# A change to a kernel

A Trainium2 kernel in raw Bass. Each change is traced through the code before it is run; then its result is given, and at the end why.

## The inputs

From the reference program:

~~~python
D_MODEL = 1024
BATCH = 1
SEQ = 1024
DEPTH = 2
GRID_W = 64
CTX_LEN = 256
N_MIXERS = 3
Q_BLOCK = 128
ROPE_THETA = 10000.0
NORM_EPS = 1e-6
GQA_HEAD_DIM = 128
GQA_HEADS = D_MODEL // GQA_HEAD_DIM
GQA_KV_HEADS = GQA_HEADS // 4
GQA_GROUP = GQA_HEADS // GQA_KV_HEADS
GQA_WIDTH = GQA_HEADS * GQA_HEAD_DIM
GQA_KV_WIDTH = GQA_KV_HEADS * GQA_HEAD_DIM
GQA_PROJ = 2 * GQA_WIDTH + 2 * GQA_KV_WIDTH
NA_HEAD_DIM = 64
NA_HEADS = D_MODEL // NA_HEAD_DIM
NA_WIDTH = NA_HEADS * NA_HEAD_DIM
NA_KH = 8
NA_KW = 16
NA_PROJ = 4 * NA_WIDTH
MLA_HEADS = 8
MLA_Q_LORA = 512
MLA_KV_LORA = 256
MLA_NOPE = 128
MLA_ROPE = 64
MLA_V = 128
MLA_WIDTH = MLA_HEADS * MLA_V
MLA_PROJ = MLA_Q_LORA + MLA_KV_LORA + MLA_ROPE + MLA_WIDTH
kernel_name = 'hybrid_gqa_natten_mla_prefix_dit'
_drawn_inputs = setup_inputs
def setup_inputs(seed: int = 0) -> dict:
    key = jax.random.key(seed)
    ks = jax.random.split(key, 24)
    f32 = jnp.float32
    D = D_MODEL
    n_a = len(range(0, DEPTH, N_MIXERS))
    n_b = len(range(1, DEPTH, N_MIXERS))
    n_c = len(range(2, DEPTH, N_MIXERS))
    def dense(k, shape):
        return jax.random.normal(k, shape, f32) * shape[-2] ** -0.5
    def gain(k, shape):
        return 1.0 + 0.05 * jax.random.normal(k, shape, f32)
    return {
        'x': jax.random.normal(ks[0], (BATCH, SEQ, D), f32),
        'c': jax.random.normal(ks[1], (BATCH, D), f32),
        'ctx': jax.random.normal(ks[2], (BATCH, CTX_LEN, D), f32),
        'c_ctx': jax.random.normal(ks[3], (D,), f32),
        'mod_w': 0.5 * dense(ks[4], (DEPTH, D, 3 * D)),
        'mod_b': 0.01 * jax.random.normal(ks[5], (DEPTH, 3 * D), f32),
        'norm_g': gain(ks[6], (DEPTH, D)),
        'final_g': gain(ks[7], (D,)),
        'ga_w_in': dense(ks[8], (n_a, D, GQA_PROJ)),
        'ga_q_g': gain(ks[9], (n_a, GQA_HEAD_DIM)),
        'ga_k_g': gain(ks[10], (n_a, GQA_HEAD_DIM)),
        'ga_w_out': dense(ks[11], (n_a, GQA_WIDTH, D)),
        'na_w_in': dense(ks[12], (n_b, D, NA_PROJ)),
        'na_rpb': 0.1 * jax.random.normal(ks[13], (n_b, NA_HEADS, 2 * NA_KH - 1, 2 * NA_KW - 1), f32),
        'na_w_out': dense(ks[14], (n_b, NA_WIDTH, D)),
        'mla_w_in': dense(ks[15], (n_c, D, MLA_PROJ)),
        'mla_q_g': gain(ks[16], (n_c, MLA_Q_LORA)),
        'mla_kv_g': gain(ks[17], (n_c, MLA_KV_LORA)),
        'mla_w_uq': dense(ks[18], (n_c, MLA_Q_LORA, MLA_HEADS * (MLA_NOPE + MLA_ROPE))),
        'mla_w_ukv': dense(ks[19], (n_c, MLA_KV_LORA, MLA_HEADS * (MLA_NOPE + MLA_V))),
        'mla_w_out': dense(ks[20], (n_c, MLA_WIDTH, D)),
    }
def setup_inputs(seed=0):
    import zlib
    import numpy as np
    out = dict(_drawn_inputs(seed))
    spreads = {}
    factors = {'ctx': 3.382, 'mod_b': 8.0, 'norm_g': 8.0, 'ga_q_g': 8.0, 'ga_k_g': 8.0, 'na_rpb': 8.0}
    for name, (base, spread) in spreads.items():
        noise = np.random.default_rng([zlib.crc32(name.encode()), seed]).standard_normal(out[name].shape)
        drawn = base * np.exp(spread * noise) if base else spread * noise
        out[name] = __import__('jax').numpy.asarray(drawn.astype(out[name].dtype))
    for name, factor in factors.items():
        out[name] = (out[name] * factor).astype(out[name].dtype)
    return out
~~~

## The kernel

This version passes the check below. Parts that the changes do not touch are left out, as marked.

~~~python
from contextlib import ExitStack, contextmanager
import numpy as np
import concourse.bass as bass
from concourse import mybir
ALU = mybir.AluOpType
ACT = mybir.ActivationFunctionType
F32 = mybir.dt.float32
F32R = mybir.dt.float32r
I32 = mybir.dt.int32
AX = mybir.AxisListType.X
P = 128
D = 1024
KT = D // P
NCTX, NLAT = 256, 1024
T = NCTX + NLAT
TT = T // P
# ... lines 17 to 19 left out
THETA = 10000.0
HD = 128
QH, KVH = 8, 2
GROUP = QH // KVH
NH, ND = 16, 64
# ... lines 25 to 29 left out
STRIPS, HALVES = 4, 2
# ... lines 31 to 38 left out
PAIRS = NH // 2
UNITS = STRIPS * PAIRS
STEPS = 4 * UNITS
ALL_CHUNKS = [(0, NCTX), (NCTX, 512), (NCTX + 512, 512)]
LAT_CHUNKS = [(NCTX, 512), (NCTX + 512, 512)]
def rope_tables():
    nf = HD // 4
    inv = (np.float32(THETA) ** (-np.arange(nf, dtype=np.float32) / np.float32(nf))).astype(np.float32)
# ... lines 47 to 66 left out
class Core:
# ... lines 68 to 72 left out
    def sb(self, name, shape, dt=F32):
        size = int(np.prod(shape[1:])) * 4
        size = (size + 63) // 64 * 64
        for r in self.free:
            if r[0] + size <= r[1]:
                at = r[0]
                r[0] += size
                return self.nc.alloc_sbuf_tensor_at(name, shape, dt, offset=at)
        raise ValueError(f"{name}: {size} bytes in {self.free}")
    def ps(self, name, shape):
        return self.stack.enter_context(self.nc.psum_tensor(name, shape, F32))
    def sem(self, name):
        self.sems.append(self.nc.alloc_semaphore(name=name))
        return self.sems[-1]
    @contextmanager
    def block(self):
        with self.nc.Block() as block:
            old = self.old_sems
# ... lines 91 to 95 left out
        for sem in old:
# ... lines 97 to 107 left out
    def place(self, *ranges):
        keep = self.free
        self.free = [[self.BASE + int(a * 1024), self.BASE + int(b * 1024)] for a, b in ranges]
        yield
        self.free = keep
class NormSteps:
    PARTS = [(0, NCTX, 1), (NCTX, NLAT, 0)]
    def __init__(self, c, consts, l, xt, hi, lo, mod, sums, t_, rb):
        self.consts, self.l, self.xt, self.hi, self.lo, self.mod, self.sums = consts, l, xt, hi, lo, mod, sums
        self.t_, self.rb = t_, rb
        self.root, self.inv = c.sb(f"root{l}", [P, TT]), c.sb(f"inv{l}", [P, TT])
        self.summed, self.rooted, self.recd, self.spread = (
            c.sem(f"{x}{l}") for x in ("summed", "rooted", "recip_done", "inv_spread"))
# ... lines 121 to 128 left out
    def spread_inverses(self, pe):
        pe.wait_ge(self.recd, 1)
        for t in range(TT):
            at = t * P + (512 - NCTX if t >= CT else 0)
            last = pe.transpose(self.rb[:, at // 512, at % 512:at % 512 + P],
                                self.inv[:, t:t + 1].broadcast_to([P, P]), self.consts["ident"][:, :])
        last.then_inc(self.spread, 1)
# ... lines 136 to 160 left out
class FirstWeights:
# ... lines 162 to 169 left out
    def split(self, pool, half):
        raw, hi, lo = (b[:, :, half * P:(half + 1) * P] for b in self.wbuf)
# ... lines 172 to 178 left out
        self.io, self.consts, self.mod, self.cols, self.banks = io, consts, mod, cols, banks
        self.row, self.w, self.halves = rows, bufs, halves
        self.loaded = [c.sem(f"wside_loaded{tag}_{i}") for i in range(len(bufs))]
        self.mm, self.rows, self.turned, self.colsd, self.gains = (c.sem(f"{x}{tag}") for x in (
            "side_mm", "side_rows", "side_turned", "side_cols", "side_gains"))
    def load(self, sp, g):
        half, n = g % 2, len(self.w)
# ... lines 186 to 188 left out
        at = j * D + b * 512
# ... lines 190 to 192 left out
        u, half, n = g // 2, g % 2, len(self.w)
# ... lines 194 to 216 left out
        at = KT * j + 4 * b
# ... lines 218 to 230 left out
        self.io, self.mod, self.cols, self.banks, self.sums = io, mod, cols, banks, sums
        self.w, self.halves, self.consts = bufs, halves, consts
# ... lines 233 to 239 left out
        at = j * D + b * 512
# ... lines 241 to 243 left out
        u, half = g // 2, g % 2
# ... lines 245 to 262 left out
        bank = self.banks[u // 4]
# ... lines 264 to 274 left out
        at = KT * j + 4 * b
# ... lines 276 to 286 left out
def norm_and_first_projections(c, io, consts, xt, hi, lo, mod, cols, first, wbuf, qk, kd, khi, klo, vhi, vlo, inv, q_split, w):
    nc = c.nc
    ident, ones, cs = consts["ident"], consts["ones"], consts["silu_cols"]
    raw, whi, wlo = wbuf
    NQK, N = QH + KVH, QH + KVH + KT
    G0, V0 = (QH + KVH + KVH) * HD, (QH + KVH) * HD
    RING = 6
    with c.scope(AREA_SCRATCH):
# ... lines 295 to 328 left out
        selector, rows = consts["selector"], work[:, 0, 0:512]
# ... lines 330 to 334 left out
        gains, rooted, recd = c.sem("gain_ready"), c.sem("qk_rooted"), c.sem("qk_recip")
# ... lines 336 to 348 left out
        with c.block() as block:
            @block.sync
            def _(sp):
# ... lines 352 to 374 left out
                def swap(m):
                    if m < QH:
                        sp.wait_ge(summed, m + 1)
                    else:
                        sp.wait_ge(normed, 3 * (m - QH + 1))
                    for b in range(4):
                        f = b ^ 1
                        sp.dma_start(work[32 * b:32 * b + 32, m % 2, 0:NLAT],
                                     head(m)[32 * f:32 * f + 32, NCTX:]).then_inc(swapped[m % 2], 16)
# ... lines 384 to 705 left out
        at = k0 + shift - c + GRID_W - 1
# ... lines 707 to 715 left out
GQA_N = len(GQA_TILES)
GQA_GROUPS = GQA_N // 2
S_RING = 5
# ... lines 719 to 740 left out
def grouped_attention(c, io, consts, qk, khi, klo, vhi, vlo, inv_qk, q_split, wa, w_out):
# ... lines 742 to 746 left out
    with c.scope(AREA_H, (170, 171)):
# ... lines 748 to 754 left out
        inv = c.sb("inv_sums", [P, 256])
        mx, sums = c.sb("mx", [P, 5, 3]), c.sb("sums", [P, GQA_N, 3])
        top = c.sb("mx_raw", [P, 5])
        nm, tot, rec = c.sb("nm", [P, 5]), c.sb("tot", [P, GQA_N]), c.sb("rec", [P, GQA_N])
        S, TB, O = c.ps("S", [P, S_RING, 512]), c.ps("TB", [P, 2, 512]), c.ps("O", [P, 512])
# ... lines 760 to 762 left out
        totd, recd, gated, invd = c.sem("g_total"), c.sem("g_recip"), c.sem("g_gated"), c.sem("g_inv")
        td, hid, lod = c.sem("g_turned"), c.sem("g_pt_hi"), c.sem("g_pt_lo")
        pvd, od, gl = c.sem("g_pv"), c.sem("g_out"), c.sem("g_gate_in")
# ... lines 766 to 789 left out
        with c.block() as block:
# ... lines 791 to 811 left out
            def _(pe):
# ... lines 813 to 832 left out
                def product(h, kv, gr, second, k):
# ... lines 834 to 846 left out
                    hi, lo = (cthi, ctlo) if q >= 8 else (pthi[:, (q // 2) % 2, :, :], ptlo[:, (q // 2) % 2, :, :])
# ... lines 848 to 869 left out
            def _(dve):
# ... lines 871 to 888 left out
                def low(h, p, k):
# ... lines 890 to 892 left out
                    hi, lo = pt(p)
# ... lines 894 to 969 left out
            def _(pool):
                def q_low(h, piece, no):
                    a, n = piece
                    pool.wait_ge(q_hi, h * 3 + no + 1)
                    pool.tensor_tensor(qlo[:, a:a + n], qk[:, bass.ds(h, 1), a:a + n].rearrange("p a n -> p (a n)"),
                                       qhi[:, a:a + n], ALU.subtract).then_inc(q_lo, 1)
                def gate(h, gr):
# ... lines 977 to 981 left out
                    pool.tensor_tensor(o, o, g[:, tok:tok + 256], ALU.mult).then_inc(gated, 1)
# ... lines 983 to 996 left out
                def split_weights(k):
# ... lines 998 to 1000 left out
                    pool.tensor_tensor(wa_lo[:, k, :], wa_raw[:, k, :], wa_hi[:, k, :], ALU.subtract).then_inc(wald, 1)
# ... lines 1002 to 1022 left out
    before = sum(4 if kind == "k" else 2 for kind, _ in PAIRS2[:j])
# ... lines 1024 to 1031 left out
def out_and_second_projections(c, io, consts, mod, qk, hi, lo, wa, w1, keys, bias0, w_out, w, w_out1):
    nc = c.nc
    ORDER = [*range(CT, TT), *range(CT)]
    N = TT
# ... lines 1036 to 1044 left out
    with c.scope((203, 203.5)):
        ss, root, inv = c.sb("x1_sums", [P, N]), c.sb("x1_root", [P, N]), c.sb("x1_inv", [P, N])
# ... lines 1047 to 1086 left out
    with c.scope():
        ps = c.ps("p2", [P, PSUM_BANKS, 512])
        wl, whd, wld = [c.sem(f"wo_loaded{k}") for k in range(4)], c.sem("wo_hi"), c.sem("wo_lo")
        ohd, old = c.sem("o_hi_done"), c.sem("o_lo_done")
# ... lines 1091 to 1111 left out
        vh, vl, vmm, voh, vout = (c.sem(x) for x in ("vw2_hi", "vw2_lo", "vmm2", "v2_hi", "v2_lo"))
# ... lines 1113 to 1168 left out
        with c.block() as block:
            @block.sync
            def _(sp):
# ... lines 1172 to 1206 left out
                def v_weights(i):
# ... lines 1208 to 1213 left out
                    else:
                        sp.wait_ge(vl, i - 1)
                    sp.dma_start(v_buffers(i)[0][:, :, :], w[:, 2 * D + 256 * i:2 * D + 256 * i + 256]
                                 .rearrange("(k p) n -> p k n", p=P)).then_inc(vld[i % 2], 16)
                def store(j, i, f=None):
                    kind, m = PAIRS2[j][0], PAIRS2[j][1] + i
                    item = item_of(j, i, f or 0)
                    slot = item % 3
                    if kind == "g":
                        sp.wait_ge(outg, max(gate_block(j, i, x) for x in range(2)) + 1)
                        sp.dma_start(io["gl"][m, :, :], gstage[:, PLACE[slot], 0:NLAT]).then_inc(stored[slot], 16)
# ... lines 1225 to 1229 left out
                    for low in range(2):
                        for a in range(2):
                            rows = slice(64 * low, 64 * low + 64)
# ... lines 1233 to 1235 left out
                            sp.dma_start(io["kq"][m, :, rows, at:at + 256].rearrange("s p n -> p s n"), from_).then_inc(stored[slot], 16)
# ... lines 1237 to 1253 left out
                def last_weights(k):
                    if k == 0:
# ... lines 1256 to 1259 left out
                        sp.wait_ge(vl, 1)
# ... lines 1261 to 1300 left out
                def first_inputs():
                    sp.wait_ge(vmm, 3 * TT)
                    sp.wait_ge(vl, 4)
# ... lines 1304 to 1325 left out
            def _(pe):
# ... lines 1327 to 1341 left out
                def step(n):
                    pe.wait_ge(old, n + 1)
# ... lines 1344 to 1435 left out
                for i in range(VB):
                    _, vwhi, vwlo = v_buffers(i)
                    pe.wait_ge(vl, i + 1)
# ... lines 1439 to 1458 left out
            def _(act):
                def o_high(n):
                    if n >= 2:
                        act.wait_ge(mm, n - 1)
                    act.copy(o_hi[:, n % 2, :, :], qk[:, :, tokens(n)]).then_inc(ohd, 1)
                def w_high(k):
                    act.wait_ge(wl[k], 16)
                    act.copy(wb_hi[:, k, :], wb_raw[:, k, :]).then_inc(whd, 1)
                def gate_row(s):
# ... lines 1468 to 1470 left out
                    act.copy(gate[:, :], ps[:, 6:8, :].rearrange("p a n -> p (a n)")).then_inc(gd, 1)
                def norm(n):
# ... lines 1473 to 1478 left out
                    act.activation(work(n), x_tile(n), ACT.Copy, scale=inv[:, n:n + 1]).then_inc(xnd, 1)
# ... lines 1480 to 1500 left out
                def cast(o):
# ... lines 1502 to 1512 left out
                    act.copy(whi[:, o % SLOTS, :, :], from_).then_inc(w2h, 1)
                def keep(j):
# ... lines 1515 to 1517 left out
                    act.copy(part1[:, :], bank(j, 0)).then_inc(kept, 1)
                def high(j, i, f):
                    kind = PAIRS2[j][0]
                    from_, slot = block_source(j, i, f), item_of(j, i, f) % 3
                    act.wait_ge(stored[slot], stored_by(item_of(j, i, f)))
# ... lines 1523 to 1530 left out
                    if kind == "q":
                        act.activation(placed(stage[:, PLACE[slot], 0:NLAT], f), strips(from_), ACT.Copy, scale=ND ** -0.5).then_inc(outh, 1)
                    elif kind == "g":
                        act.activation(placed(gstage[:, PLACE[slot], 0:NLAT], f), strips(from_), ACT.Silu).then_inc(outg, 1)
# ... lines 1535 to 1539 left out
                def high_ctx(j, i):
# ... lines 1541 to 1544 left out
                    act.copy(cstage[:, 0, :], ps[:, 6 + i, 0:NCTX]).then_inc(cth, 1)
                def v_high(i):
# ... lines 1547 to 1551 left out
                    act.copy(v_buffers(i)[1][:, :, :], v_buffers(i)[0][:, :, :]).then_inc(vh, 1)
                act.wait_ge(t1s, 3)
                act.copy(t1_hi[:, :, :], t1_raw[:, :, :]).then_inc(t1h, 1)
                for j, r, name in OP_OF:
# ... lines 1556 to 1579 left out
                    if o == 2:
                        act.wait_ge(t2s, 2)
                        act.copy(t2_hi[:, :, :], t2_raw[:, :, :]).then_inc(t2h, 1)
                    if o == 4:
                        act.wait_ge(t4s, 2)
                        act.copy(t4_hi[:, :, :], t4_raw[:, :, :]).then_inc(t4h, 1)
                    if o == 7:
                        act.wait_ge(t3s, 2)
                        act.copy(t3_hi, t3_raw).then_inc(t3h, 1)
# ... lines 1589 to 1591 left out
                for u in range(VB * TT):
# ... lines 1593 to 1595 left out
                    if u == 3:
                        act.wait_ge(g1t, 1)
                        act.copy(gate1[:, :], ps[:, 4:6, :].rearrange("p a n -> p (a n)")).then_inc(g1d, 1)
# ... lines 1599 to 1604 left out
            def _(dve):
                def o_low(n):
                    dve.wait_ge(ohd, n + 1)
                    dve.tensor_tensor(o_lo[:, :, tokens(n)], qk[:, :, tokens(n)], o_hi[:, n % 2, :, :],
                                      ALU.subtract).then_inc(old, 1)
                def w_low(k):
                    dve.wait_ge(whd, k + 1)
                    dve.tensor_tensor(wb_lo[:, k, :], wb_raw[:, k, :], wb_hi[:, k, :], ALU.subtract).then_inc(wld, 1)
                def residual(n):
# ... lines 1614 to 1616 left out
                    for b in range(2):
                        last = dve.tensor_tensor(halves(work(n), b), acc(n, b).rearrange("p (k q) -> p k q", q=P),
                                                 gate[:, 512 * b:512 * b + 512].rearrange("p (k q) -> p k q", q=P), ALU.mult)
# ... lines 1620 to 1623 left out
                def reciprocal(n):
                    dve.wait_ge(rtd, n + 1)
                    dve.reciprocal(inv[:, n:n + 1], root[:, n:n + 1]).then_inc(rcd, 1)
                def low(n):
                    dve.wait_ge(hid, n + 1)
                    dve.tensor_tensor(lo[:, :, tokens(n)], scaled[:, :, :], hi[:, :, tokens(n)], ALU.subtract).then_inc(lod, 1)
# ... lines 1630 to 1640 left out
                def t1_sum():
                    dve.wait_ge(lod, N - CT)
                    dve.tensor_tensor(t1_raw[:, :, :], part_of_h(hi, 0, 1), part_of_h(hi, 0, 0), ALU.subtract).then_inc(t1s, 1)
                    dve.wait_ge(t1s, 1)
                    dve.tensor_tensor(t1_raw[:, :, :], t1_raw[:, :, :], part_of_h(lo, 0, 1), ALU.add).then_inc(t1s, 1)
                    dve.wait_ge(t1s, 2)
                    dve.tensor_tensor(t1_raw[:, :, :], t1_raw[:, :, :], part_of_h(lo, 0, 0), ALU.subtract).then_inc(t1s, 1)
                    dve.wait_ge(t1s, 3)
                def t2_sum():
# ... lines 1650 to 1652 left out
                    dve.tensor_tensor(t2_raw[:, :, :], part_of_h(hi, 1, 1), t1_raw[:, :, :], ALU.subtract).then_inc(t2s, 1)
                    dve.wait_ge(t2s, 1)
                    dve.tensor_tensor(t2_raw[:, :, :], t2_raw[:, :, :], part_of_h(lo, 1, 1), ALU.add).then_inc(t2s, 1)
                    dve.wait_ge(t2s, 2)
                def t4_sum():
                    dve.tensor_tensor(t4_raw[:, :, :], part_of_h(hi, 1, 0), t2_raw[:, :, :], ALU.subtract).then_inc(t4s, 1)
                    dve.wait_ge(t4s, 1)
                    dve.tensor_tensor(t4_raw[:, :, :], t4_raw[:, :, :], part_of_h(lo, 1, 0), ALU.add).then_inc(t4s, 1)
                def t3_sum():
                    dve.wait_ge(spilled, 32)
                    dve.wait_ge(mm2, 7)
                    dve.tensor_tensor(t3_raw, t2_raw[:, :, :], part_of_h(hi, 0, 0), ALU.subtract).then_inc(t3s, 1)
                    dve.wait_ge(t3s, 1)
                    dve.tensor_tensor(t3_raw, t3_raw, part_of_h(lo, 0, 0), ALU.subtract).then_inc(t3s, 1)
                    dve.wait_ge(t3s, 2)
                def t_low(to, raw, high, highs, lows):
                    dve.wait_ge(highs, 1)
                    dve.tensor_tensor(to, raw, high, ALU.subtract).then_inc(lows, 1)
                def w_low2(o):
# ... lines 1672 to 1678 left out
                    dve.tensor_tensor(wlo[:, o % SLOTS, :, :], from_, whi[:, o % SLOTS, :, :], ALU.subtract).then_inc(w2l, 1)
# ... lines 1680 to 1708 left out
                def block_low(j, i, f):
# ... lines 1710 to 1712 left out
                    slot, from_ = item_of(j, i, f) % 3, block_source(j, i, f)
                    dve.wait_ge(outh, split_block(j, i, f) + 1)
                    high_, low_ = stage[:, PLACE[slot], 0:NLAT], stage[:, PLACE[slot], NLAT:2 * NLAT]
                    for s in range(STRIPS):
                        if kind == "q":
                            last = dve.scalar_tensor_tensor(
                                out=placed(low_, f)[:, s], in0=strips(from_)[:, s], scalar=ND ** -0.5,
                                in1=placed(high_, f)[:, s], op0=ALU.mult, op1=ALU.subtract)
                        else:
                            to, minus = (x[:, 256 * s:256 * s + 256].rearrange("p (r w) -> p r w", w=KEY_W)
                                         for x in (low_, high_))
                            last = dve.tensor_tensor(to, strip_keys(from_, s), minus, ALU.subtract)
                    last.then_inc(outl, 1)
                def low_ctx(j, i):
                    dve.wait_ge(cth, 2 * keys_before(j) + i + 1)
                    dve.tensor_tensor(cstage[:, 1, :], ps[:, 6 + i, 0:NCTX], cstage[:, 0, :], ALU.subtract).then_inc(ctl, 1)
                def v_low(i):
# ... lines 1730 to 1733 left out
                    dve.tensor_tensor(vwlo[:, :, :], vr[:, :, :], vwhi[:, :, :], ALU.subtract).then_inc(vl, 1)
# ... lines 1735 to 1786 left out
                for u in range(VB * TT):
# ... lines 1788 to 1792 left out
                    dve.tensor_tensor(to[:, :, 1:3, :], ps[:, V_RING[u % len(V_RING)], 0:256]
                                      .rearrange("p (a y z) -> p a y z", a=2, y=2), to[:, :, 0:4:3, :],
                                      ALU.subtract).then_inc(vout, 1)
            @block.gpsimd
            def _(pool):
# ... lines 1798 to 1802 left out
                def split(n):
# ... lines 1804 to 1809 left out
                    pool.tensor_tensor(to[1], from_, to[0], ALU.subtract).then_inc(firstl, 1)
                    pool.wait_ge(firstl, n + 1)
                def combine(o):
# ... lines 1813 to 1821 left out
                    if name == "S2":
                        pool.tensor_tensor(to, before, operand(j, "A11"), ALU.subtract).then_inc(summed, 1)
                    if name == "S3":
                        pool.tensor_tensor(to, operand(j, "A11"), operand(j, "A21"), ALU.subtract).then_inc(summed, 1)
                    if name == "S4":
                        pool.tensor_tensor(to, operand(j, "A12"), operand(j, "A22"), ALU.subtract).then_inc(halfsum, 1)
# ... lines 1828 to 1838 left out
                for k in range(KT):
                    pool.wait_ge(w1l[k], 16)
                    pool.tensor_tensor(w1_raw[:, k, :], w1_raw[:, k, :], gate1[:, :], ALU.mult).then_inc(w1g, 1)
# ... lines 1842 to 1844 left out
                    pool.tensor_tensor(w1_lo[:, k, :], w1_raw[:, k, :], w1_hi[:, k, :], ALU.subtract).then_inc(w1d, 1)
# ... lines 1846 to 1848 left out
KQ = 2 * STRIP_KEYS + 4 * 256
KQ_IN = 2 * STRIP_KEYS + 2 * 256
def neighbourhood_and_out(c, io, consts, keys, bias0, w_hi, w_lo):
    nc = c.nc
    with c.scope((0, 80), (112, 134.5)):
# ... lines 1854 to 1863 stand in the diff
        half = consts["silu_pad"][:, :, :].rearrange("p k n -> p (k n)")
        x, work, gain = c.sb("x_strip", [P, D]), c.sb("x_work", [P, D]), c.sb("final_gain", [P, D])
        nm, sums, rec, ss, mean, rinv, newton = (consts["selector"][:, 8 * i:8 * i + 8] for i in range(7))
    with c.scope():
        S, TB = c.ps("nS", [P, 2, 512]), c.ps("nTB", [P, 2, 512])
        O, acc = c.ps("nO", [P, 2, 512]), c.ps("nacc", [P, 2, 512])
        turnd = c.sem("q_swapped")
        gl, zero = c.sem("gain_in"), c.sem("bias_zeroed")
        qkl, vl = [c.sem(f"qk_in{i}") for i in range(2)], [c.sem(f"v_in{i}") for i in range(2)]
        bl = [c.sem(f"bias_in{i}") for i in range(3)]
        qkd, mxd, expd, recd, td, hid, lod = (c.sem(x_) for x_ in (
            "n_scores", "n_max", "n_exp", "n_recip", "n_turned", "n_pt_hi", "n_pt_lo"))
        pvd, halfd, invd, sumd, gid, od, ohd, old = (c.sem(x_) for x_ in (
            "n_pv", "n_half", "n_inv", "n_summed", "n_gate_inv", "n_gated", "n_o_hi", "n_o_lo"))
# ... lines 1878 to 1888 stand in the diff
        SETS = 3
        def S_(a, n):
            return S[:, :, :].rearrange("p b n -> p (b n)")[:, a:a + n]
        def place(p):
            u = p // 4
            return u // PAIRS, u % PAIRS, (p // 2) % 2, p % 2, u % 2
        def key_pieces(p):
            _, i, a, f, slot = place(p)
            own = NH * NCTX + KQ * slot + STRIP_KEYS * a + P * f
# ... lines 1898 to 1901 left out
        def rows(a):
            return slice(64 * a, 64 * a + 64)
# ... lines 1904 to 1914 left out
        END = STEPS + 32 + O1 + 4
        with c.block() as block:
            @block.sync
            def _(sp):
                def bias_in(gr):
                    s, i, a, _, _ = place(2 * gr)
# ... lines 1921 to 1923 left out
                def kq_in(u):
                    s, i, slot = u // PAIRS, u % PAIRS, u % 2
                    if u >= 2:
                        sp.wait_ge(qkd, 4 * (u - 2) + 4)
                    sp.dma_start(kq[:, slot, 0:KQ_IN].bitcast(F32), io["kq"][i, s]).then_inc(qkl[slot], 16)
                def vg_in(u):
                    s, i, slot = u // PAIRS, u % PAIRS, u % 2
                    if u >= 2:
                        sp.wait_ge(pvd, 2 * (u - 2) + 2)
                    for r in range(4):
# ... lines 1934 to 1942 stand in the diff
                for u in range(UNITS):
                    if u + 1 < UNITS:
                        kq_in(u + 1)
                        bias_in(2 * u + 2)
                    vg_in(u)
                    if u + 1 < UNITS:
                        bias_in(2 * u + 3)
                    if u == PAIRS + 2:
                        sp.dma_start(gain[:, :], io["final_g"].rearrange("(a d) -> a d", a=1).broadcast_to([P, D])).then_inc(gl, 16)
            @block.tensor
            def _(pe):
                def scores(p):
                    s, i, a, f, slot = place(p)
                    if p % 4 == 0 and p:
                        pe.wait_ge(qkl[slot], 16 * (p // 8 + 1))
# ... lines 1958 to 1961 left out
                    q1, q2 = kq[:, slot, at:at + P], kq[:, slot, at + 512:at + 512 + P]
# ... lines 1963 to 1966 left out
                def turn(p, k):
                    _, _, _, f, _ = place(p)
                    b0, n, _ = turns(f, k)
                    if k == 0:
                        pe.wait_ge(expd, p + 1)
                    if p:
                        pe.wait_ge(lod, 2 * (p - 1) + k + 1)
                    for b in range(n):
# ... lines 1975 to 1993 stand in the diff
                    work_ = [[(4, 4, 0, 256), (5, 5, 0, 256), (1, 1, 0, 256)],
                             [(2, 2, 0, 256), (0, 0, 0, P), (3, 3, P, P)]][second]
                    for n, (j, v, at, width) in enumerate(work_):
                        stat = vs[:, slot, v, a * P:(a + 1) * P]
                        first, final = not second and n == 0, second and n == 2
                        pe.matmul(to[:, at:at + width], stat, hi[:, 256 * j + at:256 * j + at + width], start=first, stop=False)
                        last = pe.matmul(to[:, at:at + width], stat, lo[:, 256 * j + at:256 * j + at + width], start=False, stop=final)
                    if second:
                        last.then_inc(pvd, 1)
                def out_project(tile, b, k):
                    s, f = tile // 2, tile % 2
                    if f == 0 and b == 0:
                        pe.wait_ge(old, PAIRS * s + k + 1)
# ... lines 2007 to 2009 left out
                    h, l = (o_[:, s % 2, k, f * P:(f + 1) * P] for o_ in (ohi, olo))
                    pe.matmul(acc[:, b, :], h, w_hi[:, k, cols], start=(k == 0), stop=False)
                    pe.matmul(acc[:, b, :], h, w_lo[:, k, cols], start=False, stop=False)
                    last = pe.matmul(acc[:, b, :], l, w_hi[:, k, cols], start=False, stop=(k == PAIRS - 1))
                    last.then_inc(om, 1)
                for p in range(END):
                    q = p - LAG
                    if p < STEPS:
                        scores(p)
                    if 0 <= q < STEPS:
                        turn(q, 0)
                        turn(q, 1)
                    gr = (p - PV + 1) // 2
                    if 0 <= gr < STEPS // 2:
                        product(gr, (p - PV + 1) % 2 == 1)
# ... lines 2025 to 2027 left out
            def _(act):
# ... lines 2029 to 2033 left out
                def high(p, k):
                    _, _, _, f, _ = place(p)
                    _, n, j = turns(f, k)
                    act.wait_ge(td, 2 * p + k + 1)
                    if k == 0 and f == 0 and p // 2 >= 2:
                        act.wait_ge(pvd, p // 2 - 1)
                    act.copy(pthi[:, p // 2 % 2, j:j + 2 * n - 1:2, :],
                             TB[:, k, 0:n * P].rearrange("p (b q) -> p b q", q=P)).then_inc(hid, 1)
                def fold(gr):
# ... lines 2043 to 2051 stand in the diff
                        act.wait_ge(st, 16 * tile)
                    act.activation(work[:, :], x_of(tile), ACT.Square, scale=D ** -0.5,
                                   accum_out=ss[:, tile:tile + 1]).then_inc(sqd, 1)
                    if tile >= LATE:
                        act.wait_ge(sqd, tile + 1)
                        act.activation(mean[:, tile:tile + 1], ss[:, tile:tile + 1], ACT.Sqrt,
                                       bias=consts["eps"][:, :]).then_inc(late, 1)
                def x_in(tile):
                    if tile >= TILES - 2:
                        act.wait_ge(mxd, STEPS - 4 + 2 * (tile - TILES + 2))
# ... lines 2062 to 2072 left out
                for p in range(END):
                    q = p - LAG
                    if p == 4 * PAIRS + 2:
                        x_in(0)
                    if 0 <= p - 1 < STEPS:
                        exps(p - 1)
                    if 0 <= q < STEPS:
                        high(q, 0)
# ... lines 2081 to 2086 stand in the diff
                    for later in (4, 6):
                        done = o_step(p - later)
                        if not (done and done[1] == 1 and done[2] == PAIRS - 1 and (later == 4) == (done[0] >= LATE)):
                            continue
                        x_out(done[0])
                        if done[0] + 1 < TILES - 2:
                            x_in(done[0] + 1)
                    if p == STEPS + 1:
                        act.activation(mean[:, TILES - 1:TILES], consts["eps"][:, :], ACT.Sqrt).then_inc(switched, 1)
                        act.wait_ge(switched, 1)
                    if p in (STEPS - 2, STEPS):
                        x_in(TILES - 2 + (p - STEPS + 2) // 2)
# ... lines 2099 to 2102 left out
            def _(dve):
                def biggest(p):
                    _, _, _, f, _ = place(p)
# ... lines 2106 to 2111 left out
                    dve.wait_ge(qkd, p + 1)
                    if p >= 3:
                        dve.wait_ge(td, 2 * (p - 3) + 2)
                    dve.tensor_tensor_reduce(out=prob[:, p % 3, :], in0=S_(512 - NCTX, NKEYS), in1=bias[gr % SETS][:, f, :],
                                             scale=-1.0, scalar=3e38, op0=ALU.add, op1=ALU.min,
# ... lines 2117 to 2122 stand in the diff
                    _, n, j = turns(f, k)
                    dve.wait_ge(hid, 2 * p + k + 1)
                    to = slice(j, j + 2 * n - 1, 2)
                    dve.tensor_tensor(ptlo[:, p // 2 % 2, to, :], TB[:, k, 0:n * P].rearrange("p (b q) -> p b q", q=P),
                                      pthi[:, p // 2 % 2, to, :], ALU.subtract).then_inc(lod, 1)
                def unite(gr):
                    _, _, a, _, _ = place(2 * gr)
                    dve.wait_ge(halfd, gr + 1)
                    dve.tensor_tensor(half[rows(a), :], O[rows(a), gr % 2, 0:256], half[rows(a), :], ALU.add).then_inc(sumd, 1)
                def residual(tile, b):
                    dve.wait_ge(om, 16 * tile + 8 * b + 8)
# ... lines 2134 to 2147 left out
                def finish(tile):
                    if tile < LATE:
                        dve.wait_ge(rootd, tile + 1)
                    else:
                        dve.wait_ge(late, tile - LATE + 1)
                        dve.reciprocal(rinv[:, tile:tile + 1], mean[:, tile:tile + 1]).then_inc(lated, 1)
                        dve.wait_ge(lated, tile - LATE + 1)
                    for b in range(2):
                        cols = slice(512 * b, 512 * b + 512)
                        dve.scalar_tensor_tensor(out=work[:, cols], in0=x_of(tile)[:, cols], scalar=rinv[:, tile:tile + 1],
                                                 in1=gain[:, cols], op0=ALU.mult, op1=ALU.mult).then_inc(outd, 1)
                for p in range(END):
                    q = p - LAG
                    if p < STEPS:
                        biggest(p)
                    if p > OUT and (p - OUT) % 2 == 1 and (p - OUT) // 2 < STEPS // 2:
                        unite((p - OUT) // 2)
                    if 0 <= q < STEPS:
                        low(q, 0)
                        low(q, 1)
                    if 0 <= p - 1 < STEPS:
                        reciprocal(p - 1)
                    done = o_step(p - 1)
                    if done and done[2] == PAIRS - 1:
                        residual(done[0], done[1])
                    done = o_step(p - 3)
                    if done and done[1] == 1 and done[2] == PAIRS - 1:
# ... lines 2175 to 2179 left out
                    if done and done[1] == 1 and done[2] == PAIRS - 1 and done[0] < LATE:
                        if done[0] == 0:
                            dve.wait_ge(gl, 16)
                        finish(done[0])
            @block.gpsimd
            def _(pool):
                for i in range(1, SETS):
                    pool.memset(bias[i][:, :, 0:NCTX], 0.0).then_inc(zero, 1)
                def root(tile):
                    m, y, t = (x_[:, tile:tile + 1] for x_ in (mean, rinv, newton))
                    pool.wait_ge(rtd, tile + 1)
                    pool.tensor_scalar(y, y, SEED, None, ALU.mult).then_inc(rcd, 1)
                    for n in range(3):
                        at = 12 * tile + 4 * n + 1
                        pool.wait_ge(rcd, at)
                        pool.tensor_tensor(t, y, y, ALU.mult).then_inc(rcd, 1)
                        pool.wait_ge(rcd, at + 1)
                        pool.tensor_tensor(t, t, m, ALU.mult).then_inc(rcd, 1)
                        pool.wait_ge(rcd, at + 2)
                        pool.tensor_scalar(t, t, -0.5, 1.5, op0=ALU.mult, op1=ALU.add).then_inc(rcd, 1)
                        pool.wait_ge(rcd, at + 3)
                        pool.tensor_tensor(y, y, t, ALU.mult).then_inc(rootd if n == 2 else rcd, 1)
                def swap(u):
                    if u >= UNITS:
                        return
                    slot = u % 2
                    pool.wait_ge(qkl[slot], 16 * (u // 2 + 1))
                    for x in range(2):
                        pool.tensor_copy(kq[64 * x:64 * x + 64, slot, KQ_IN:],
                                         kq[64 - 64 * x:128 - 64 * x, slot, 2 * STRIP_KEYS:KQ_IN]).then_inc(turnd, 1)
# ... lines 2210 to 2244 stand in the diff
        with c.scope(AREA_CONST):
            consts = {"ident": c.sb("ident", [P, P]), "ones": c.sb("ones", [P, 1]), "eps": c.sb("eps", [P, 1]),
                      "silu_cols": c.sb("silu_cols", [P, 16]), "silu_pad": c.sb("silu_pad", [P, KT, 32]),
                      "lane_sum": c.sb("lane_sum", [P, 2]), "selector": c.sb("selector", [P, 63])}
            mod, cols = c.sb("mod", [P, 2, 24, 2]), c.sb("cols", [P, 66])
            inv = c.sb("qk_inv", [P, QH + KVH, TT])
# ... lines 2251 to 2254 left out
        io["bias_table"] = scratch("bias_scratch", [NH, KINDS, P, HALVES, LOCAL])
        io["gd"] = scratch("gate_scratch", [KT, P, T])
        io["kq"] = scratch("kq_scratch", [PAIRS, STRIPS, P, KQ_IN])
        io["kc"] = scratch("k_ctx_scratch", [PAIRS, P, 2, NCTX])
        io["vd"] = scratch("v_scratch", [PAIRS, 4, GRID_W, 4, 4 * ND])
        io["vc"] = scratch("v_ctx_scratch", [PAIRS, P, CT, 4 * ND])
        io["gl"] = scratch("gate1_scratch", [KT, P, NLAT])
        io["b12"] = scratch("b12_scratch", [2, P, 4, 512])
        with c.scope(AREA_H):
            hi, lo = c.sb("h_hi", [P, KT, T], F32R), c.sb("h_lo", [P, KT, T], F32R)
# ... lines 2265 to 2282 left out
        with c.scope((134.5, 139.5)):
            bias0 = c.sb("bias_set0", [P, HALVES, NKEYS])
        ga, na, ga_out, na_out = io["ga_w_in"], io["na_w_in"], io["ga_w_out"], io["na_w_out"]
        steps = [
            lambda: norm_and_first_projections(c, io, consts, xt, hi, lo, mod, cols, FirstWeights(c, "q0", ga, 0, wbuf),
                                               wbuf, qk, kd, khi, klo, vhi, vlo, inv, q_split, ga),
            lambda: grouped_attention(c, io, consts, qk, khi, klo, vhi, vlo, inv, q_split, wa, ga_out),
            lambda: out_and_second_projections(c, io, consts, mod, qk, hi, lo, wa, w1, keys, bias0, ga_out, na, na_out),
# ... lines 2291 to 2308 left out
    io, in_map = {}, {}
# ... lines 2310 to 2313 left out
        io[name] = nc.dram_tensor(f"in_{name}", a.shape, _mybir.dt.from_np(a.dtype), kind="ExternalInput").ap()
# ... lines 2315 to 2318 left out
~~~

## The check

Each version is built for the chip and then run in the instruction-level simulator with its race detector on. The run must end, and the outputs must be finite and agree with the reference within bounds. A version can fail by a data race, a semaphore race, a deadlock, NaN or inf, wrong values, a read of memory that it has not written, or a refusal by the build. The simulator fills memory that was never written with NaN and refuses most reads of bytes that still belong to an earlier tile. The race detector takes semaphore waits and drains, with what follows from them, as order. Queue order serves between TensorE's matmuls and transposes, except in the row-tile case below; on another engine it does not order a compute instruction's write after an earlier compute instruction's read, whatever the distance. It also counts as data races, when nothing orders them, two engines on one PSUM bank and 32-partition quadrant, reads included; two matmuls from different row tiles of one tiling mode into one bank and quadrant; and two Pool instructions in which different Q7 cores both read or both write the same 16 partitions, the cores being counted from each operand's start partition. A wait on an engine's compute instruction covers its earlier compute instructions. Most reads of SBUF or PSUM bytes last written under another tensor's name are refused, padding included.

## Change 1, to the kernel above

~~~diff
--- before.py
+++ after.py
@@ -1854,10 +1854,12 @@
         kc = keys[:, 0:NH * NCTX].rearrange("p (h n) -> p h n", h=NH)
         kq = keys[:, NH * NCTX:].rearrange("p (s n) -> p s n", s=2)
         with c.place((112, 134.5)):
-            g = c.sb("gate_in1", [P, 3, 256])
+            g, both0 = c.sb("gate_in1", [P, 2, 256]), c.sb("n_rec_both0", [P, HALVES, 2, 64])
             bias = [bias0, *(c.sb(f"bias_set{i}", [P, HALVES, NKEYS]) for i in (1, 2))]
             prob = c.sb("nprob", [P, 3, NKEYS])
             inv, o = (c.sb(f"n_{x}", [P, 256]) for x in ("inv", "o"))
+        with c.place((205.5, 207)):
+            both = [both0, c.sb("n_rec_both1", [P, HALVES, 2, 64])]
         vs = c.sb("v_strip", [P, 2, 6, 256], F32R)
         pthi, ptlo = c.sb("npt_hi", [P, 2, 12, P], F32R), c.sb("npt_lo", [P, 2, 12, P], F32R)
         ohi, olo = c.sb("on_hi", [P, 2, PAIRS, 256], F32R), c.sb("on_lo", [P, 2, PAIRS, 256], F32R)
@@ -1878,11 +1880,12 @@
         om, xl, x2d, sqd, rtd, rcd, outd, st = (c.sem(x_) for x_ in (
             "l_mm", "x1_in", "x2_half", "x2_squared", "x2_seeded", "x2_newton", "x_out", "x_stored"))
         meand, rootd, late, switched = c.sem("x2_mean"), c.sem("x2_root_done"), c.sem("x2_late_root"), c.sem("root_table_in")
-        lated = c.sem("x2_late_recip")
+        lated, repd, invt = c.sem("x2_late_recip"), c.sem("n_rec_spread"), c.sem("n_inv_turned")
         x_last, st_last = [c.sem(f"x1_last_in{b}") for b in range(2)], [c.sem(f"x_last_stored{b}") for b in range(2)]
         LAG = 2
         PV = LAG + 3
         OUT = PV + 1
+        INV = PV + 2
         O1 = 4
         TILES = STRIPS * HALVES
         LATE = TILES - 3
@@ -1934,9 +1937,9 @@
                         sp.dma_start(vs[KEY_W * r:KEY_W * r + KEY_W, slot, 0:4, :].bitcast(F32),
                                      io["vd"][i, r, FIRST_COL[s]:FIRST_COL[s] + KEY_W]).then_inc(vl[slot], 16)
                     sp.dma_start(vs[:, slot, 4:6, :].bitcast(F32), io["vc"][i]).then_inc(vl[slot], 16)
-                    if u >= 3:
-                        sp.wait_ge(gid, 2 * (u - 3) + 2)
-                    sp.dma_start(g[:, u % 3, :], io["gl"][i, :, s * 256:s * 256 + 256]).then_inc(vl[slot], 16)
+                    if u >= 2:
+                        sp.wait_ge(gid, u - 1)
+                    sp.dma_start(g[:, u % 2, :], io["gl"][i, :, s * 256:s * 256 + 256]).then_inc(vl[slot], 16)
                 sp.sem_inc(qkl[0], 16)
                 sp.sem_inc(bl[0], 16)
                 bias_in(1)
@@ -1975,19 +1978,23 @@
                         last = pe.transpose(TB[:, k, b * P:(b + 1) * P], prob[:, p % 3, (b0 + b) * P:(b0 + b + 1) * P],
                                             consts["ident"][:, :])
                     last.then_inc(td, 1)
+                def spread_inverses(u):
+                    pe.wait_ge(repd, 2 * u + 2)
+                    if u:
+                        pe.wait_ge(invd, u)
+                    for f in range(HALVES):
+                        last = pe.transpose(O[:, 1, 256 + f * P:256 + (f + 1) * P],
+                                            both[u % 2][:, f, :, :].rearrange("p a n -> p (a n)"), consts["ident"][:, :])
+                    last.then_inc(invt, 1)
                 def product(gr, second):
                     _, _, a, _, slot = place(2 * gr)
                     hi, lo = (t[:, gr % 2, :, :].rearrange("p j q -> p (j q)") for t in (pthi, ptlo))
                     to = O[:, gr % 2, 0:256]
                     if not second:
-                        pe.wait_ge(recd, 2 * gr + 2)
                         if gr >= 2:
                             pe.wait_ge(sumd, gr - 1)
-                            pe.wait_ge(invd, gr - 1)
-                        for r in range(2):
-                            at = (2 * gr + r) % 8
-                            pe.transpose(O[:, gr % 2, 256 + r * P:256 + (r + 1) * P],
-                                         rec[:, at:at + 1].broadcast_to([P, P]), consts["ident"][:, :])
+                        if a == 1:
+                            spread_inverses(gr // 2)
                         pe.wait_ge(lod, 4 * gr + 4)
                         if gr % 2 == 0:
                             pe.wait_ge(vl[slot], 96 * (gr // 4 + 1))
@@ -2043,9 +2050,13 @@
                     _, _, a, _, _ = place(2 * gr)
                     act.wait_ge(pvd, gr + 1)
                     if gr >= 2:
-                        act.wait_ge(od, gr - 1)
-                    act.copy(inv[rows(a), :], O[rows(a), gr % 2, 256:512]).then_inc(invd, 1)
+                        act.wait_ge(od, gr // 2)
                     act.copy(half[rows(a), :], O[rows(1 - a), gr % 2, 0:256]).then_inc(halfd, 1)
+                def take_inverses(u):
+                    act.wait_ge(invt, u + 1)
+                    if u:
+                        act.wait_ge(od, u)
+                    act.copy(inv[:, :], O[:, 1, 256:512]).then_inc(invd, 1)
                 def norm(tile):
                     act.wait_ge(x2d, 2 * tile + 2)
                     if tile:
@@ -2081,6 +2092,8 @@
                         high(q, 1)
                     if p >= OUT and (p - OUT) % 2 == 0 and (p - OUT) // 2 < STEPS // 2:
                         fold((p - OUT) // 2)
+                    if p >= INV and (p - INV) % 4 == 0 and (p - INV) // 4 < UNITS:
+                        take_inverses((p - INV) // 4)
                     done = o_step(p - 2)
                     if done and done[1] == 1 and done[2] == PAIRS - 1:
                         norm(done[0])
@@ -2117,6 +2130,8 @@
                                              accum_out=nm[:, p % 4:p % 4 + 1]).then_inc(mxd, 1)
                 def reciprocal(p):
                     dve.wait_ge(expd, p + 1)
+                    if p >= 8:
+                        dve.wait_ge(repd, p // 2 - 3)
                     dve.reciprocal(rec[:, p % 8:p % 8 + 1], sums[:, p % 8:p % 8 + 1]).then_inc(recd, 1)
                 def low(p, k):
                     _, _, _, f, _ = place(p)
@@ -2210,35 +2225,42 @@
                         pool.wait_ge(turnd, 2 * (u - 1) + x + 1)
                 pool.wait_ge(zero, SETS - 1)
                 swap(1)
-                for gr in range(STEPS // 2):
-                    s, i, a, _, slot = place(2 * gr)
-                    if a == 0:
-                        if gr:
-                            pool.wait_ge(old, gr // 2)
-                        swap(gr // 2 + 2)
-                    if gr >= 24 and gr % 8 == 0:
-                        root(gr // 8 - 3)
-                    pool.wait_ge(invd, gr + 1)
-                    if a == 0:
-                        pool.wait_ge(vl[slot], 96 * (gr // 4 + 1))
-                    if gr >= 2:
-                        pool.wait_ge(od, gr - 1)
-                    pool.tensor_tensor(inv[rows(a), :], inv[rows(a), :], g[rows(a), gr // 2 % 3, :], ALU.mult).then_inc(gid, 1)
-                    pool.wait_ge(gid, gr + 1)
-                    pool.wait_ge(sumd, gr + 1)
-                    if a == 0 and gr >= 2:
-                        pool.wait_ge(old, gr // 2)
-                    pool.tensor_tensor(o[rows(a), :], half[rows(a), :], inv[rows(a), :], ALU.mult).then_inc(od, 1)
-                    if a == 1:
-                        u = gr // 2
-                        pool.wait_ge(od, gr + 1)
-                        if s >= 2:
-                            pool.wait_ge(om, 32 * (s - 2) + 32)
-                        hi, lo = (o_[:, s % 2, i, :].rearrange("p (h r c) -> p r h c", h=2, c=8) for o_ in (ohi, olo))
-                        raw = o[:, :].rearrange("p (r h c) -> p r h c", h=2, c=8)
-                        pool.tensor_copy(hi, raw).then_inc(ohd, 1)
-                        pool.wait_ge(ohd, u + 1)
-                        pool.tensor_tensor(lo, raw, hi, ALU.subtract).then_inc(old, 1)
+                def replicate(gr):
+                    if gr >= 2 * UNITS:
+                        return
+                    u, a = gr // 2, gr % 2
+                    pool.wait_ge(recd, 2 * gr + 2)
+                    if u >= 2:
+                        pool.wait_ge(invt, u - 1)
+                    at = 2 * gr % 8
+                    pool.tensor_copy(both[u % 2][:, :, a, :],
+                                     rec[:, at:at + 2].unsqueeze(2).broadcast_to([P, HALVES, 64])).then_inc(repd, 1)
+                    pool.wait_ge(repd, gr + 1)
+                replicate(0)
+                replicate(1)
+                for u in range(UNITS):
+                    s, i, slot = u // PAIRS, u % PAIRS, u % 2
+                    if u:
+                        pool.wait_ge(old, u)
+                    swap(u + 2)
+                    if u >= 12 and u % 4 == 0:
+                        root(u // 4 - 3)
+                    replicate(2 * u + 2)
+                    pool.wait_ge(invd, u + 1)
+                    pool.wait_ge(vl[slot], 96 * (u // 2 + 1))
+                    pool.tensor_tensor(inv[:, :], inv[:, :], g[:, u % 2, :], ALU.mult).then_inc(gid, 1)
+                    pool.wait_ge(gid, u + 1)
+                    replicate(2 * u + 3)
+                    pool.wait_ge(sumd, 2 * u + 2)
+                    pool.tensor_tensor(o[:, :], half[:, :], inv[:, :], ALU.mult).then_inc(od, 1)
+                    pool.wait_ge(od, u + 1)
+                    if s >= 2:
+                        pool.wait_ge(om, 32 * (s - 2) + 32)
+                    hi, lo = (o_[:, s % 2, i, :].rearrange("p (h r c) -> p r h c", h=2, c=8) for o_ in (ohi, olo))
+                    raw = o[:, :].rearrange("p (r h c) -> p r h c", h=2, c=8)
+                    pool.tensor_copy(hi, raw).then_inc(ohd, 1)
+                    pool.wait_ge(ohd, u + 1)
+                    pool.tensor_tensor(lo, raw, hi, ALU.subtract).then_inc(old, 1)
 def backbone(nc, io, stop=None):
     with ExitStack() as stack:
         c = Core(nc, stack)
~~~

### Trace

1. The hunks in order.
- Allocation: `g` shrinks to `[P, 2, 256]`; new `both0` in (112, 134.5), new `n_rec_both1` in (205.5, 207).
- New semaphores `repd`, `invt`; `INV = PV + 2 = 7` (PV 5, OUT 6, UNITS 32).
- `vg_in`: slot `u % 2`, wait `gid >= u - 1`.
- PE: `spread_inverses(u)` transposes `both[u % 2]` into `O[:, 1, 256:512]`; `product` loses its `recd` and `invd` waits and its transposes.
- ACT: `fold` waits `od >= gr // 2` and loses the `inv` copy; new `take_inverses`.
- ACT loop: `take_inverses` at p = 7, 11, ...
- DVE: `reciprocal` waits `repd >= p // 2 - 3`.
- Pool: loop per unit, new `replicate`.

2. Space. `g` drops from 3072 to 2048 bytes and `both0` adds 2·2·64·4 = 1024, so the sum in (112, 134.5) is unchanged. `both1` takes 1024 of 1536 bytes. `Core.BASE`, the SBUF top and other users of 205.5–207 are left out. `replicate` writes each `both` under its own name, halves a = 0 and 1, and `pe.wait_ge(repd, 2 * u + 2)` puts both writes before the read.

3. Operands. Pool touches only SBUF: `rec`, `both`, `inv`, `g`, `half`, `o`. These outputs and inputs all start at partition 0, and the source is `[P, 2, 64]` like the destination. Each transpose is fp32 `[128, 128]` into columns 256–383 or 384–511 of one bank. Output partition a·64+n, column f·128+q receives `rec[q]` of step 4u+2a+f, the layout the old per-row copy gave.

4. Issue steps. `product(gr, False)` sits at p = 2gr+4, the second half at 2gr+5. So `spread_inverses(u)` (gr = 2u+1) is at p = 4u+6. ACT: `fold(gr)` at 2gr+6, `take_inverses(u)` at 4u+7. DVE: `unite(gr)` at 2gr+7, `reciprocal(x)` at x+1.

5. Is `rec` overwritten early? `reciprocal(8)` writes column 0, read by `replicate(0)`; it waits `repd >= 1`. p = 9 gives 1, p = 10 gives 2 (columns 2–3, `replicate(1)`), p = 127 gives 60, covering `replicate(59)`, which reads steps 118–119. `pool.wait_ge(recd, 2 * gr + 2)` orders the read after the writes. Closed.

6. Is `both` overwritten under the transpose? `replicate(4)` (u = 2) waits `invt >= 1`, which is spread(0), the reader of `both[0]`. For u = 31 it waits 30, spread(29), same slot. Consecutive writes are separated by `pool.wait_ge(repd, gr + 1)`.

7. `g`: `vg_in(2)` waits `gid >= 1`, the multiply of unit 0; `gid` now counts once per unit. Six DMAs give 96 per unit, matching `96 * (u // 2 + 1)`. The next load on that `vl` follows `gid >= u + 1`, which follows Pool's wait; no mixing of increments.

8. `inv`, `half`, `o`. `take_inverses(u)` waits `od >= u`, the last read of `inv` by unit u−1; Pool waits `invd >= u + 1`, then `gid`. `fold(2)` and `fold(3)` wait `od >= 1`, unit 0's read of all of `half`. Pool's read waits `sumd >= 2u + 2`, and `old >= u` guards `o`. These close.

9. PSUM bank `O[:, 1]`, PE against the others. Spread(u) writes all four quadrants. Earlier users: `unite(2u−1)`, covered by `pe.wait_ge(sumd, gr - 1)` = 2u; `fold(2u−1)`, covered through `halfd` before that `unite`; take(u−1), covered by `invd >= u`.

10. The later users of that bank. `take_inverses(u)` reads `O[:, 1, 256:512]` on all 128 partitions after only `invt >= u + 1` and `od >= u`. In the same `product(2u+1, False)` call, right after the spread, PE waits `lod >= 4gr + 4` and issues matmuls to `O[:, 1, 0:256]`; `stat` has P columns, so all quadrants are written. The second half follows at p = 4u+7. The Trainium skill, "PSUM — Partial Sum Buffer", states that two engines on one bank and quadrant collide even at disjoint columns, and the check counts this as a race. The old copy stood behind `act.wait_ge(pvd, gr + 1)`; that wait stays in `fold` and does not move with the copy.

11. Does another wait put take(0) after product(1)? Product(1) ends with `pvd` = 2. ACT before take(0) at p = 7: `fold(0)` at p = 6 waits `pvd >= 1`; `high(4, 0)` waits `pvd >= 4 // 2 - 1 = 1`; `high(5, k)` at p = 7 waits `td >= 11, 12`, which is `turn(5, k)`, issued by PE at p = 7. PE's p = 7 runs `turn(5)` after `product(1, False)` of p = 6, so the first-half matmuls are covered by that wait. This narrows step 10: the first half is ordered. The second half, `product(1, True)`, is issued at p = 7 after `turn(5, 1)`. ACT's `exps(6)` comes earlier and depends on `scores(6)`, also earlier in PE's queue. Nothing ACT has waited on lies past `product(1, True)`.

12. Does product(1, True) wait for take(0)? With `second` true the whole `if not second:` block is skipped, and the printed lines show no wait before its six matmuls. PE's waits at p = 7 are `expd >= 6` and `lod >= 2·4 + k + 1` = 9, 10, which are `low(4, ·)`, behind `high(4, ·)` at ACT's p = 6, before take(0). `invd >= 1` first appears at spread(1), p = 10. The waits in `scores(7)` are partly left out; they precede `turn(5)`, on which take(0) depends through `high(5, ·)`, so they cannot include take(0) without a cycle. The ACT read and the PE writes of bank `O[:, 1]` are unordered. They are also close in time: both become ready right after `turn(5, 1)`. The pattern repeats for u = 15 (p = 67) and u = 31 (p = 131, where no `high` precedes and even less is ordered).

13. DVE against take(u): `unite(2u+1)` waits `halfd >= 2u + 2`, from `fold(2u+1)` at 4u+8, after take(u) on ACT; the wait covers it.

14. Deadlock before p = 7? Spread(0) needs `replicate(0, 1)`, which need `recd >= 4`, DVE p = 4, needing `expd >= 4` only. Spread(1) at PE p = 10 needs `replicate(3)`, after `gid` of unit 0 (take(0), `vl[0] >= 96`) and `recd >= 8` (DVE p = 8). DVE reaches that through `unite(0)` and `low(6)`, needing PE p = 8 only. `swap(2)` at u = 0 needs `kq_in(2)`, behind `qkd >= 4`. No cycle appears. In the middle, `vg_in(u)` needs `gid >= u − 1`, reached near p = 4u−1, ahead of `product(2u)` at 4u+4.

15. Weighing. Space, SBUF hazards and semaphore counts close. The missing order between `act.copy(inv[:, :], O[:, 1, 256:512])` and the second-half matmuls into `O[:, 1, 0:256]` holds on every schedule and arises already at unit 0. Only the unseen placement of 205.5–207 could come earlier. The forecast is a PSUM bank race.

Verdict before the run: it fails with a data race (chance of passing: 4 in 100).

### Result

The version failed with a data race.

~~~text
PsumBankConflict: PSUM bank conflict (core 0): Activation READ(nO) and the earlier PE WRITE(nO) both use PSUM bank 5, partitions 0-31, and nothing orders them: the earlier instruction is PE instruction #7034 and engine Activation is only synchronized with PE instructions through #7028.
Prior Instruction I-15078 :  PE Matmult out=[dt.float32@nO_set+640:[[1024, 128], [1, 128]]] in=[dt.float32r@npt_lo_14409_set+2432:[[3072, 128], [1, 128]], dt.float32r@v_strip_14407_set+896:[[3072, 128], [1, 128]]] start_tensor_calc=False stop_tensor_calc=True tile_size=(128, 128) tile_position=(0, 0)  update:S[n_pv]++1
Current Instruction I-18212 : ACT TensorCopy wait:S[n_inv_turned]>=1 out=[dt.float32@n_inv_14404_set:[[256, 128], [1, 256]]] in=[dt.float32@nO_set+768:[[1024, 128], [1, 256]]]  update:S[n_inv]++1
~~~

## Trying a fix

Step 12 found this race. The matmul at `nO_set+640`, with `S[n_pv]`, ends `product(1, True)`; its six matmuls fill the gap from #7028 to #7034. The read at `nO_set+768` is `take_inverses(0)`. ACT needs `pvd >= 2 * u + 2`; `fold` waits too late.

~~~diff
--- before.py
+++ after.py
@@ -2055,4 +2055,5 @@
                 def take_inverses(u):
                     act.wait_ge(invt, u + 1)
+                    act.wait_ge(pvd, 2 * u + 2)
                     if u:
                         act.wait_ge(od, u)
~~~

The wait puts both halves of `product(2u+1)` before the copy, and `invd >= u + 1` keeps the next bank 1 writes behind it; `unite(2u+1)` still follows through `fold`. PE reaches that product at the same step from `turn(4u+5)`, needing nothing of the copy, so no cycle appears. Bank 0 is unaffected. The remaining risk is the unseen use of 205.5 to 207 and left-out waits near the tail. Chance of passing: 88 in 100.

The patched version passed the check.

The run confirms the cure in the simulator; the patched version was not run on a chip. `act.wait_ge(pvd, 2 * u + 2)` is the order that was missing. It gives up the overlap of the copy, and of what stands behind it in ACT's queue, with the second half. By the printed lines the odd call of `fold`, behind its `pvd` wait and before its copy into `half`, would also serve. The forecast's "from `turn(4u+5)`" fails at u = 31: step 129 does not exist.

## Why change 1 failed

The rule comes from the Trainium skill, "PSUM — Partial Sum Buffer", and the check applies it: two engines may not touch one bank and quadrant unordered, even at disjoint columns. Before the change the copy stood in `fold` behind `act.wait_ge(pvd, gr + 1)`.

A chip would be harmed where the accesses overlap: the same page measures `PSUM_COLLISION`, status 1004 and wrong reads. This kernel on a chip: not run.

The trace in hindsight. Steps 11 and 12 decided it. Step 11 narrowed step 10's wider suspicion correctly.

Step 14 is false in "needing `expd >= 4` only": DVE reaches `reciprocal(3)` after `biggest(4)` (`qkd >= 5`, `td >= 4`) and `low(2, ·)` (`hid >= 5, 6`). These need PE no later than p = 4, so no cycle follows.

Step 7 is false in "The next load on that `vl` follows `gid >= u + 1`": in `vg_in(u + 2)` only the sixth load, into `g`, stands behind that wait, and the five before it wait only `pvd >= 2u + 2`. Its conclusion holds, because that `pvd` follows PE's own `pe.wait_ge(vl[slot], 96 * (gr // 4 + 1))`, so the six loads of unit u have all landed before the next begins.

Step 2 (placement at 205.5–207), step 11 (`exps`) and step 12 (waits in `scores`) rested on left-out lines. The patched version keeps that placement and passed. The trace named no second fault, and the run showed none.

To carry over. When a PSUM read is moved earlier onto a semaphore of its own producer, list every access of another engine to the same bank and quadrant, at any columns, and find the wait or chain of waits that orders each one before or after the read. The wait left behind at the old place may have been the one doing that.
